# A change to a kernel

A Trainium2 kernel in Tile for eight cores. Each change is traced through the code before it is run; then its result is given, and at the end why.

## The inputs

From the reference program:

~~~python
D_MODEL = 2048
BATCH = 1
SEQ = 512
DEPTH = 1
N_MIXERS = 4
N_HEADS = 16
HEAD_DIM = D_MODEL // N_HEADS
MLA_HEADS = 16
MLA_Q_LORA = 512
MLA_KV_LORA = 512
MLA_NOPE = 128
MLA_ROPE = 64
MLA_V = 128
ROPE_THETA = 10000.0
HGRN_EXPAND = 128
HGRN_HEADS = D_MODEL // HGRN_EXPAND
HGRN_KDIM = HGRN_EXPAND
HGRN_VDIM = D_MODEL // HGRN_HEADS
HGRN_CHUNK = 64
Q_BLOCK = 128
MOBA_BLOCK = 256
MOBA_TOPK = 3
MOBA_Q_CHUNK = 16
D_FF = 4 * D_MODEL
ALPHA = float((2 * DEPTH) ** 0.25)
BETA = float((8 * DEPTH) ** -0.25)
LN_EPS = 1e-5
RMS_EPS = 1e-6
N_MLA_LAYERS = len(range(0, DEPTH, N_MIXERS))
N_HGRN_LAYERS = len(range(1, DEPTH, N_MIXERS))
N_SB_LAYERS = len(range(2, DEPTH, N_MIXERS))
N_MOBA_LAYERS = len(range(3, DEPTH, N_MIXERS))
kernel_name = "hybrid_mla_hgrn2_stickbreak_moba_deepnorm"
F32 = jnp.float32
_drawn_inputs = setup_float32
def setup_float32(seed: int = 0) -> dict:
    key = jax.random.key(0)
    ks = jax.random.split(key, 20)
    def dense(k, shape, fan_in, scale=1.0):
        return jax.random.normal(k, shape, F32) * (scale * fan_in ** -0.5)
    def gain(k, shape):
        return 1.0 + 0.05 * jax.random.normal(k, shape, F32)
    D = D_MODEL
    mla_in_w = MLA_Q_LORA + MLA_KV_LORA + MLA_ROPE
    return {
        "x": jax.random.normal(ks[0], (BATCH, SEQ, D), F32),
        "mla_w_in": dense(ks[1], (N_MLA_LAYERS, D, mla_in_w), D),
        "mla_q_norm": gain(ks[2], (N_MLA_LAYERS, MLA_Q_LORA)),
        "mla_kv_norm": gain(ks[3], (N_MLA_LAYERS, MLA_KV_LORA)),
        "mla_w_uq": dense(ks[4], (N_MLA_LAYERS, MLA_Q_LORA, MLA_HEADS * (MLA_NOPE + MLA_ROPE)), MLA_Q_LORA),
        "mla_w_ukv": dense(ks[5], (N_MLA_LAYERS, MLA_KV_LORA, MLA_HEADS * (MLA_NOPE + MLA_V)), MLA_KV_LORA),
        "mla_w_o": dense(ks[6], (N_MLA_LAYERS, MLA_HEADS * MLA_V, D), MLA_HEADS * MLA_V, BETA),
        "hgrn_w_in": dense(ks[7], (N_HGRN_LAYERS, D, 4 * D), D),
        "hgrn_lb_logits": 0.1 * jax.random.normal(ks[8], (DEPTH, D), F32),
        "hgrn_o_norm": gain(ks[9], (N_HGRN_LAYERS, D)),
        "hgrn_w_o": dense(ks[10], (N_HGRN_LAYERS, D, D), D, BETA),
        "sb_w_in": dense(ks[11], (N_SB_LAYERS, D, 3 * D), D),
        "sb_w_o": dense(ks[12], (N_SB_LAYERS, D, D), D, BETA),
        "moba_w_in": dense(ks[13], (N_MOBA_LAYERS, D, 3 * D), D),
        "moba_w_o": dense(ks[14], (N_MOBA_LAYERS, D, D), D, BETA),
        "ln_g": gain(ks[15], (DEPTH, 2, D)),
        "ln_b": 0.02 * jax.random.normal(ks[16], (DEPTH, 2, D), F32),
        "mlp_w1": dense(ks[17], (DEPTH, D, D_FF), D),
        "mlp_w2": dense(ks[18], (DEPTH, D_FF, D), D_FF, BETA),
    }
def setup_float32(seed=0):
    import zlib
    import numpy as np
    out = dict(_drawn_inputs(seed))
    spreads = {}
    factors = {'mla_q_norm': 8.0, 'mla_kv_norm': 8.0}
    for name, (base, spread) in spreads.items():
        noise = np.random.default_rng([zlib.crc32(name.encode()), seed]).standard_normal(out[name].shape)
        drawn = base * np.exp(spread * noise) if base else spread * noise
        out[name] = __import__('jax').numpy.asarray(drawn.astype(out[name].dtype))
    for name, factor in factors.items():
        out[name] = (out[name] * factor).astype(out[name].dtype)
    return out
def setup_inputs():
    return {k: jnp.asarray(v).astype(jnp.bfloat16) for k, v in setup_float32(0).items()}
~~~

## The kernel

This version passes the check below. Parts that the changes do not touch are left out, as marked.

~~~python
from functools import partial
import ml_dtypes
import numpy as np
import concourse.bass as bass
from concourse import mybir
BF = mybir.dt.bfloat16
F32 = mybir.dt.float32
F16 = mybir.dt.float16
ACT = mybir.ActivationFunctionType
ALU = mybir.AluOpType
AX = mybir.AxisListType
ET = mybir.EngineType
G8 = [list(range(8))]
ALPHA = float(2 ** 0.25)
LN_EPS = 1e-5
RMS_EPS = 1e-6
SCALE = float(192 ** -0.5)
CORES = ("core_a", "core_b", "hbm")
def input_shard_spec():
    return {
        "x": (None, "core_a", None),
        "mla_w_uq": (None, None, CORES),
        "mla_w_ukv": (None, None, CORES),
        "mla_w_o": (None, None, CORES),
        "mlp_w1": (None, None, CORES),
        "mlp_w2": (None, CORES, None),
    }
def rope_tables():
    inv = 1.0 / (10000.0 ** (np.arange(0, 64, 2, dtype=np.float32) / np.float32(64)))
    ang = np.arange(512, dtype=np.float32)[:, None] * inv[None, :].astype(np.float32)
    c, s = np.cos(ang).T, np.sin(ang).T
    return c, s
def kernel(tc, ins, outs):
# ... lines 34 to 41 left out
    ):
        def bank(dt=F32, n=512):
            return pp.tile([128, n], dt, name="bank", tag="bank")
        def sb(shape, dt, name, tag=None):
            return wp.tile(shape, dt, name=name, **({"tag": tag} if tag else {}))
# ... lines 47 to 50 left out
        bf = ml_dtypes.bfloat16
        blk_np = ((pr[:, None] // 8 == pr[None, :] // 8) / 2048.0).astype(np.float32)
        sel8_np = (pr[None, :] % 8 == np.arange(8)[:, None]).astype(bf)
        rc, rs = rope_tables()
        tab_np = np.stack([rc, rs], 1).astype(np.float16)
# ... lines 56 to 61 left out
        nc.vector.memset(ones[:], 1.0)
        ident = sb([128, 128], BF, "ident")
        nc.gpsimd.affine_select(out=ident[:], in_=ones[:], compare_op=ALU.is_equal, fill=0.0, base=0, pattern=[[-1, 128]], channel_multiplier=1)
        permq = sb([128, 128], BF, "permq")
        iv, pv = (a[:].rearrange("p (a s j) -> p a s j", a=2, s=2) for a in (ident, permq))
        mask = sb([128, 128], BF, "mask")
        nc.gpsimd.affine_select(out=mask[:], in_=junk[:, 0:128], compare_op=ALU.is_ge, fill=-1e30, base=0, pattern=[[-1, 128]], channel_multiplier=1)
        xs = [sb([128, 2048], BF, f"x{t}", f"yb{t}") for t in range(2)]
        win = sb([128, 16, 256], BF, "win", "hid")
        wrope = sb([128, 16, 16], BF, "wrope")
        w_in = ins["mla_w_in"][0].rearrange("(k p) c -> p k c", p=128)
        tabd = nc.inline_tensor(tab_np)
        for t in range(2):
            nc.sync.dma_start(out=xs[t][:], in_=x[0, t * 128:(t + 1) * 128, :])
        for i in range(4):
            nc.sync.dma_start(out=win[:, 4 * i:4 * i + 4, :], in_=w_in[:, 4 * i:4 * i + 4, bass.ds(quarter * 256, 256)])
        vec = sb([40, 128], BF, "vec")
        vecO = sb([2, 128], BF, "vecO")
        rows = lambda a: a.rearrange("(k p) -> k p", p=128)
        nc.scalar.dma_start(out=vec[0:4, :], in_=rows(ins["mla_q_norm"][0]))
        nc.scalar.dma_start(out=vec[4:8, :], in_=rows(ins["mla_kv_norm"][0]))
        nc.scalar.dma_start(out=vec[8:24, :], in_=rows(ins["ln_g"][0, 0]))
        nc.scalar.dma_start(out=vec[24:40, :], in_=rows(ins["ln_b"][0, 0]))
        wuq = sb([128, 4, 384], BF, "wuq", "wuq")
        nc.sync.dma_start(out=wuq[:], in_=ins["mla_w_uq"][0].rearrange("(k p) c -> p k c", p=128))
        nc.sync.dma_start(out=wrope[:], in_=w_in[:, :, bass.ds(quarter * 16 + 1024, 16)])
        tab32 = sb([32, 2, 512], F16, "tab32", "obuf")
        nc.sync.dma_start(out=tab32[:], in_=tabd[:])
        ktab = sb([128, 2, 2, 64], F16, "ktab", "rowsT")
        ktabd = nc.inline_tensor(ktab_np)
        nc.sync.dma_start(out=ktab[:], in_=ktabd[:])
        wkv = sb([128, 4, 512], BF, "wkv", "wkv")
        nc.sync.dma_start(out=vecO[:], in_=rows(ins["ln_g"][0, 0])[bass.ds(pid * 2, 2), :])
        def const(shape, dt, name, arr, tag=None):
            t = sb(shape, dt, name, tag)
            d = nc.inline_tensor(arr, name=name + "_d")
            nc.gpsimd.dma_start(out=t[:], in_=d[:])
            return t
        sel8 = const([8, 128], BF, "sel8", sel8_np)
        gbs = sb([8, 4, 256], BF, "gbs")
        for i, n in enumerate(("ln_g", "ln_b")):
            nc.gpsimd.dma_start(out=gbs[:, i::2, :], in_=ins[n][0].rearrange("i (b f) -> b i f", b=8))
        rep = const([32, 2, 128], F16, "rep", rep_np)
        epsr = sb([128, 1], F32, "epsr")
        nc.vector.memset(epsr[:], RMS_EPS)
        epsl = sb([128, 1], F32, "epsl")
        nc.vector.memset(epsl[:], LN_EPS)
        big = sb([128, 4 * 2048], BF, "big")
        ag1 = [big[:, i * 2048:(i + 1) * 2048].bitcast(F16).rearrange("p (r f) -> p r f", r=8) for i in range(2)]
        krw = big[:, 4096:4352].bitcast(F16).rearrange("p (r f) -> p r f", r=8)
        xcT = sb([128, 2, 512], BF, "xcT")
        oT = [[sb([128, 8, 256], BF, f"oT{H}{h}") for h in range(2)] for H in range(2)]
        zTx = [sb([128, 8, 258], BF, f"zT0{c}") for c in range(2)]
        zT = [[a[:, :, 0:256] for a in zTx], [a[:] for a in oT[0]]]
        ob = [zT[t // 2][t % 2] for t in range(4)]
        rq = sb([128, 8, 2], F32, "rq")
        rx = [sb([128, 8, 4], F32, f"rx{H}") for H in range(2)]
        nN = oT[1][0][:, 0:4, :]
        shared = [big[:], xcT[:], rq[:]] + [b[:] for q in oT for b in q] + [a for a in zT[0]] + [b[:] for b in rx]
        wo = sb([128, 16, 256], BF, "wo")
        w1 = sb([128, 16, 1024], BF, "w1")
        w2 = sb([128, 8, 2048], BF, "w2")
        wor = ins["mla_w_o"][0].rearrange("(k p) c -> p k c", p=128)
        w1r = ins["mlp_w1"][0].rearrange("(k p) c -> p k c", p=128)
        w2r = ins["mlp_w2"][0].rearrange("(k p) c -> p k c", p=128)
        with (
            tc.collective(replica_groups=G8, shared_outs=shared, sems=32) as cc,
            tc.manual_schedule(engines={ET.PE, ET.Activation, ET.DVE, ET.Pool, ET.SP}),
        ):
            S = iter(cc.sems)
            def send(dst, src, how, **kw):
                s = next(S)
                inc = cc.remote_dma_broadcast_einops(dst, src, remote_sem=s, **how, **kw)
                return lambda: cc.wait_inc(s, inc, acquire=[dst])
            AG = {"repeat": "R p f -> S p R f"}
            arrive = {}
            def gate(dst, src):
                nc.vector.tensor_copy(dst, src)
            for i in range(2):
                nc.gpsimd.tensor_copy(pv[:, :, i], iv[:, :, 1 - i])
            krz = sb([128, 2, 512], F16, "krz")
            nc.gpsimd.memset(krz[:], 0.0)
            def warm(n):
                b = bank()
                for i in range(n):
                    nc.tensor.matmul(b[:], ones[:, 0:128], junk[:], start=True, stop=True)
            warm(7)
            gbx = sb([128, 4, 256], BF, "gbx")
            def gains2():
                for i in range(2):
                    b = bank()
                    nc.tensor.matmul(b[:], sel8[:], gbs[:, 2 * i:2 * i + 2, :].rearrange("p i f -> p (i f)"), start=True, stop=True)
                    nc.scalar.activation(gbx[:, 2 * i:2 * i + 2, :].rearrange("p i f -> p (i f)"), b[:], ACT.Copy, scale=ALPHA if i == 0 else 1.0)
            xT = sb([128, 16, 256], BF, "xT", "xT2")
            for t in range(2):
                for g in range(2):
                    b = bank(BF, 1024)
                    for i in range(8):
                        nc.tensor.transpose(b[:, i * 128:(i + 1) * 128], xs[t][:, (g * 8 + i) * 128:(g * 8 + i + 1) * 128], ident[:])
                    (nc.vector.tensor_copy if g == 0 else nc.scalar.copy)(
                        xT[:, g * 8:(g + 1) * 8, t * 128:(t + 1) * 128], b[:].rearrange("p (k c) -> p k c", k=8))
            bt = bank(BF, 1024)
            nc.tensor.transpose(bt[:, 0:40], vec[:], ident[0:40, 0:40])
            gv = sb([128, 42], F32, "gv")
            nc.vector.tensor_copy(gv[:, 0:40], bt[:, 0:40])
            for c in range(2):
                nc.vector.tensor_copy(zTx[c][:, :, 256:258].rearrange("p k i -> p i k"), gv[:, 8:40].rearrange("p (i k c) -> p c i k", i=2, c=2)[:, c])
            gains2()
            xo = sb([128, 16, 64], BF, "xo", "xo")
            nc.vector.tensor_copy(xo[:], xT[:, :, bass.ds((pid_dve % 4) * 64, 64)])
            p1 = sb([128, 2, 256], F16, "p1", "p1")
            gown = sb([128, 2], F32, "gown")
            nc.vector.tensor_copy(gown[:], gv[:, bass.ds((pid_dve % 4) * 2, 2)])
            sq = sb([128, 2, 256], BF, "sq", "sq")
            hps = [bank(), bank()]
            def mm1(c, ks):
                for k in ks:
                    nc.tensor.matmul(hps[c][:, 0:256], win[:, k, c * 128:(c + 1) * 128], xT[:, k, :], start=k == 0, stop=k == 15)
            def send_h(c):
                nc.scalar.activation(p1[:, c, :], hps[c][:, 0:256], ACT.Copy, scale=gown[:, c:c + 1])
                arrive["ag1", c] = send(ag1[c], p1[:, c, :], AG)
                nc.scalar.activation(sq[:, c, :], hps[c][:, 0:256], ACT.Square)
            mm1(0, range(0, 8))
            mm1(1, range(0, 4))
# ... lines 186 to 188 left out
            send_h(1)
            b = bank()
            for t in range(2):
                for k in range(16):
                    nc.tensor.matmul(b[:, t * 16:(t + 1) * 16], xT[:, k, t * 128:(t + 1) * 128], wrope[:, k, :], start=k == 0, stop=k == 15)
            krp = sb([128, 32], F16, "krp")
            nc.vector.tensor_copy(krp[:], b[:, 0:32])
            arrive["kr"] = send(krw, krp[:], AG)
            for i in range(2):
                nc.gpsimd.tensor_copy(wkv[:, i, 0:1], junk[:, 0:1])
                nc.sync.dma_start(out=wkv[:, i::2, :], in_=ins["mla_w_ukv"][0].rearrange("(k p) c -> p k c", p=128)[:, i::2, :])
            tab = sb([128, 2, 512], F16, "tab", "tab")
            tb = []
# ... lines 202 to 213 left out
            def load_w1(ch, i):
                sl = (slice(None), slice(8 * i, 8 * i + 8), slice(ch * 512, ch * 512 + 512))
                nc.sync.dma_start(out=w1[sl], in_=w1r[sl])
# ... lines 217 to 233 left out
            def token_scales():
                s8 = tp.tile([128, 4, 2], F32, name="s8")
                nc.vector.tensor_tensor(s8[:], rq[:, 0:8:2, :], rq[:, 1:8:2, :], ALU.add)
                nc.scalar.activation(s8[:], s8[:], ACT.Ln, bias=epsr[:], scale=1.0 / 512)
                nc.scalar.activation(rst[:].rearrange("p a b t -> p (a b) t"), s8[:], ACT.Exp, scale=-0.5)
                nc.vector.tensor_scalar(rsq[:], rst[:, :, 0, :], SCALE, None, ALU.mult)
            banks = {}
            def group(key, lhs, rhs, ks):
                if key not in banks:
                    banks[key] = bank()
                for k in ks:
                    nc.tensor.matmul(banks[key][:, 0:256], lhs(k), rhs(k), start=k == 0, stop=k == 3)
            every = (0, 2, 1, 3)
            def q_nope(H, ks=every):
                for h in range(2):
                    group(("qn", H, h), lambda k: wuq[:, k, h * 192:h * 192 + 128], lambda k: lora(0, k, H), ks)
            def q_nope2(H):
                for h in range(2):
                    nc.scalar.copy(qn[:, h, cols(H)], banks["qn", H, h][:, 0:256])
            def q_rope(H, ks=every):
                group(("qr", H), lambda k: wqr[:, k], lambda k: lora(0, k, H), ks)
            def q_rope2(H):
                b = banks["qr", H]
                t1 = tp.tile([128, 256], F32, name="tq0", bufs=1)
                t2 = tp.tile([128, 256], F16, name="tq1", bufs=1)
                nc.vector.tensor_tensor(t2[:], b[:, 0:256], tab[:, 1, cols(H)], ALU.mult)
                nc.vector.tensor_tensor(t1[:], b[:, 0:256], tab[:, 0, cols(H)], ALU.mult)
                banks["tq", H] = t1, t2
            def q_rope3(H):
                t1, t2 = banks["tq", H]
                b = bank()
                nc.tensor.matmul(b[:, 0:256], permq[:], t2[:], start=True, stop=True)
                nc.vector.tensor_tensor(qr[:, cols(H)], b[:, 0:256], t1[:], ALU.add)
            rks = {}
            dgk = {}
            def k_scale(H, eng):
                for t in range(2):
                    dgk[H, t] = tp.tile([128, 128], F16, name="dgk", bufs=4)
                    eng.tensor_scalar(dgk[H, t][:], ident[:], rst[:, H, 1, t:t + 1], None, ALU.mult)
            def k_scale2(H):
                b = bank()
                for t in range(2):
                    nc.tensor.matmul(b[:, t * 128:(t + 1) * 128], ones[:], dgk[H, t][:], start=True, stop=True)
                rks[H] = tp.tile([128, 256], F32, name="rk")
                nc.scalar.copy(rks[H][:], b[:, 0:256])
            def k_nope(H, ks=every):
                for h in range(2):
                    group(("kn", H, h), lambda k: wkv[:, k, h * 256:h * 256 + 128], lambda k: lora(1, k, H), ks)
            def k_nope2(H):
                for h in range(2):
                    nc.vector.tensor_tensor(kn[:, h, cols(H)], banks["kn", H, h][:, 0:256], rks[H][:], ALU.mult)
            rot = {}
            def k_rope(H, eng):
                raw = krw[:, H * 4:H * 4 + 4, :].rearrange("p q c -> p (q c)")
                if H == 0:
# ... lines 289 to 300 left out
            def k_rope2(H):
                b = bank()
                for t in range(2):
                    nc.tensor.matmul(b[:, t * 128:(t + 1) * 128], rot[H][:, t].rearrange("p h c -> p (h c)"), ident[:], start=True, stop=True)
                for h in range(2):
                    p = slice(h * 64, h * 64 + 64)
                    nc.scalar.copy(krz[p, h, cols(H)], b[p, 0:256])
            def values(H, ts=range(2)):
                for t in ts:
                    b = bank()
                    for k in range(4):
                        nc.tensor.matmul(b[:, 0:256], lora(1, k, H)[:, t * 128:(t + 1) * 128],
                                         wkv[:, k, :].rearrange("p (h s c) -> p s h c", h=2, s=2)[:, 1], start=k == 0, stop=k == 3)
                    nc.scalar.activation(vv[:, H * 2 + t, :], b[:, 0:256], ACT.Copy, scale=rst[:, H, 1, t:t + 1])
# ... lines 315 to 317 left out
            def att1(h, t):
                n = (t + 1) * 128
                H = t // 2
# ... lines 321 to 324 left out
                nm = tp.tile([128, 1], F32, name="nm", bufs=3)
                nc.vector.reduce_max(nm[:], b[:, 0:n], AX.X, negate=True)
                nms = tp.tile([128, 1], F32, name="nms", bufs=3)
                r = rsq[:, H, t % 2:t % 2 + 1]
                nc.vector.tensor_tensor(nms[:], nm[:], r, ALU.mult)
                P = tp.tile([128, 512], F16, name="P", bufs=4)
                l = tp.tile([128, 1], F32, name="l", bufs=4)
                nc.scalar.activation(P[:, 0:n], b[:, 0:n], ACT.Exp, bias=nms[:], scale=r, accum_out=l[:])
                att[h, t] = P, l
            def att_d(h, t):
                P, l = att[h, t]
                rl = tp.tile([128, 1], F32, name="rl", bufs=4)
                nc.vector.reciprocal(rl[:], l[:])
                dg = tp.tile([128, 128], F16, name="dg", bufs=4)
                nc.vector.tensor_scalar(dg[:], ident[:], rl[:], None, ALU.mult)
                att[h, t] = P, dg
            def att2(h, ts, copy):
                b = bank()
                n = 0
                for t in ts:
                    P, dg = att[h, t]
                    for k in range(t + 1):
                        nc.tensor.matmul(b[:, n:n + 128], P[:, k * 128:(k + 1) * 128], dg[:], start=True, stop=True)
                        n += 128
                PT = tp.tile([128, 512], F16, name="PT", bufs=4)
                copy(PT[:, 0:n], b[:, 0:n])
                n = 0
                for t in ts:
                    att[h, t] = PT[:, n:n + (t + 1) * 128]
                    n += (t + 1) * 128
            def att3(h, t):
                PT = att[h, t]
                H = t // 2
                if t % 2 == 0:
                    po[H, h] = bank()
                o = po[H, h][:, (t % 2) * 128:(t % 2) * 128 + 128]
                for k in range(t + 1):
                    nc.tensor.matmul(o, vv[:, k, h * 128:(h + 1) * 128], PT[:, k * 128:(k + 1) * 128], start=k == 0, stop=k == t)
                if t % 2 == 1:
                    nc.scalar.copy(obuf[:, H, h, :], po[H, h][:, 0:256])
                    arrive["o", H, h] = send(oT[H][h][:], obuf[:, H, h, :], AG)
            py = {}
            xg = sb([128, 2, 512], F32, "xg")
            def residual1():
                arrive["xc"]()
                for c in range(2):
                    nc.vector.tensor_scalar(xg[:, c, :], xcT[:, c, :], gv[:, 40 + c:41 + c], ALPHA, ALU.mult, ALU.mult)
            def proj(H, h):
                for c in range(2):
                    if h == 0:
                        py[H, c] = bank()
                    for R in range(8):
                        nc.tensor.matmul(py[H, c][:, 0:256], wo[:, 2 * R + h, c * 128:(c + 1) * 128], oT[H][h][:, R, :],
                                         start=h == 0 and R == 0, stop=h == 1 and R == 7)
# ... lines 379 to 381 left out
            def resid(H):
                cols = slice(H * 256, H * 256 + 256)
                for c in range(2):
                    nc.vector.scalar_tensor_tensor(zg[:, c, cols], py[H, c][:, 0:256], gv[:, 40 + c:41 + c], xg[:, c, cols], ALU.mult, ALU.add)
                    arrive["z", H, c] = send(zT[H][c], zg[:, c, cols], AG)
            def resid2(H):
                cols = slice(H * 256, H * 256 + 256)
                for c in range(2):
                    nc.vector.scalar_tensor_tensor(z[:, c, cols], xcT[:, c, cols], ALPHA, py[H, c][:, 0:256], ALU.mult, ALU.add)
                    nc.scalar.activation(zs[:, c, cols], z[:, c, cols], ACT.Square)
            def stats(H):
                b = bank()
                for t in range(2):
                    m = slice(H * 256 + t * 128, H * 256 + t * 128 + 128)
                    for i, src in enumerate((z, zs)):
                        for c in range(2):
                            nc.tensor.matmul(b[:, t * 2 + i:t * 2 + i + 1], src[:, c, m], ones[:, 0:1], start=c == 0, stop=c == 1)
                nc.vector.tensor_copy(st[:, H, :], b[:, 0:4])
                arrive["st", H] = send(rx[H][:], st[:, H, :], AG)
            mr = sb([128, 2, 2, 4], F32, "mr")
            msB = sb([128, 2, 2, 256], F16, "msB", "tab")
            dgm = sb([128, 2, 2, 128], F16, "dgm", "rowsT")
            def stats2(H):
                arrive["st", H]()
                s4 = tp.tile([128, 2, 2], F32, name="s4")
                nc.vector.tensor_reduce(s4[:].rearrange("p a b -> p (a b)"), rx[H][:].rearrange("p r f -> p f r"), AX.X, ALU.add)
                mean = mr[:, H, :, 0]
                nc.vector.tensor_scalar(mean, s4[:, :, 0], 1.0 / 2048, None, ALU.mult)
                m2 = tp.tile([128, 2], F32, name="m2")
                nc.vector.tensor_tensor(m2[:], mean, mean, ALU.mult)
                var = tp.tile([128, 2], F32, name="var")
                nc.vector.scalar_tensor_tensor(var[:], s4[:, :, 1], 1.0 / 2048, m2[:], ALU.mult, ALU.subtract)
                lv = tp.tile([128, 2], F32, name="lv")
                nc.scalar.activation(lv[:], var[:], ACT.Ln, bias=epsl[:])
                nc.scalar.activation(mr[:, H, :, 3], lv[:], ACT.Exp, scale=0.5)
                nc.scalar.activation(mr[:, H, :, 1], lv[:], ACT.Exp, scale=-0.5)
                nc.scalar.activation(mr[:, H, :, 2], lv[:], ACT.Exp, scale=-1.0)
                for i in range(2):
                    for t in range(2):
                        nc.vector.tensor_scalar(dgm[:, i, t, :], ident[:], mr[:, H, t, 3 * i:3 * i + 1], 2.0 * i - 1.0, ALU.mult, ALU.mult)
            def stats3(H):
                b = bank()
                for i in range(2):
                    for t in range(2):
                        nc.tensor.matmul(b[:, i * 256 + t * 128:i * 256 + t * 128 + 128], ones[:], dgm[:, i, t, :], start=True, stop=True)
                nc.scalar.copy(msB[:, H].rearrange("p i c -> p (i c)"), b[:])
            cs = sb([128, 8, 2], F32, "cs")
            hid = sb([128, 8, 512], BF, "hid", "hid")
            pm = {}
            def up(H, g, c, Rs=range(8), hook=None):
                fs = range(4 * g, 4 * g + 4)
                n = 258 if H == 0 else 256
                src = zTx[c] if H == 0 else zT[1][c]
                if c == 0:
                    if Rs[0] == 0:
                        for f in fs:
                            pm[H, f] = bank()
                    for R in Rs:
                        for f in fs:
                            nc.tensor.matmul(pm[H, f][:, 0:n], w1[:, 2 * R, f * 128:(f + 1) * 128], src[:, R, :], start=R == 0, stop=False)
                    return
                for f in fs:
                    for R in range(8):
                        nc.tensor.matmul(pm[H, f][:, 0:n], w1[:, 2 * R + 1, f * 128:(f + 1) * 128], src[:, R, :], start=False, stop=R == 7)
                    if H == 0:
                        nc.vector.tensor_copy(cs[:, f, :], pm[H, f][:, 256:258])
                    if hook and f < fs[2]:
                        continue
                    if hook and f == fs[2]:
                        hook()
                        finish(H, f - 2)
                        finish(H, f - 1)
                    finish(H, f)
            def finish(H, f):
                t1 = tp.tile([128, 256], F32, name="t1")
                nc.vector.scalar_tensor_tensor(t1[:], msB[:, H, 0, :], cs[:, f, 0:1], pm[H, f][:, 0:256], ALU.mult, ALU.add)
                t2 = tp.tile([128, 256], BF, name="t2")
                nc.vector.scalar_tensor_tensor(t2[:], msB[:, H, 1, :], cs[:, f, 1:2], t1[:], ALU.mult, ALU.add)
                rl = tp.tile([128, 256], BF, name="relu", bufs=2)
                nc.scalar.activation(rl[:], t2[:], ACT.Relu)
                nc.gpsimd.tensor_tensor(hid[:, f, H * 256:H * 256 + 256], rl[:], rl[:], ALU.mult)
            def normed(H):
                for t in range(2):
                    b = bank(BF, 1024)
                    for c in range(2):
                        nc.tensor.transpose(b[:, c * 128:(c + 1) * 128], z[:, c, H * 256 + t * 128:H * 256 + t * 128 + 128], ident[:])
                    nc.vector.tensor_scalar(nn[:, H * 2 + t, :], b[:, 0:256], mr[:, H, t, 0:1], mr[:, H, t, 1:2], ALU.subtract, ALU.mult)
            ah = sb([128, 4, 256], BF, "ah", "xo")
            def residual2():
                w = send(nN, nn, {"rearrange": "R (S j) t f -> S (j R) t f"})
                w()
                bc = lambda i: gbx[:, i:i + 1, :].to_broadcast([128, 4, 256])
                nc.vector.tensor_tensor(ah[:], nN, bc(0), ALU.mult)
                nc.vector.tensor_tensor(ah[:], ah[:], bc(1), ALU.add)
            ybs = {}
            rbh = [[big[:, t * 2048 + hf * 1024:t * 2048 + hf * 1024 + 1024].rearrange("p (r f) -> p r f", r=8) for hf in range(2)] for t in range(4)]
            rbq = [rbh[3][1].rearrange("p r f -> p (r f)")[:, i * 512:(i + 1) * 512].rearrange("p (r f) -> p r f", r=8) for i in range(2)]
            w2v = w2[:].rearrange("p k (b s f) -> p k s b f", b=8, s=2)
            w2q = w2[:].rearrange("p k (b s q f) -> p k s q b f", b=8, s=2, q=2)
            def down(t, after={}):
                yb = sb([128, 2, 1024], BF, f"yb{t}", ("yb0", "yb1", "xT2")[t % 3])
                s = mr[:, t // 2, t % 2, 2:3]
                how = {"rearrange": "R (S j) (b f) -> S (j b) R f"}
                for c in range(4):
                    hf, bh = c // 2, c % 2
                    fine = t == 3 and hf == 1
                    if fine and bh == 1:
                        for i, (lo, n) in enumerate(((0, 4), (4, 2), (6, 2))):
                            b = bank()
                            for f in range(8):
                                nc.tensor.matmul(b[:, 0:n * 64], hid[:, f, t * 128:(t + 1) * 128], w2q[:, f, 1, 1, lo:lo + n, :], start=f == 0, stop=f == 7)
                            o = yb[:, 1, 512 + lo * 64:512 + lo * 64 + n * 64]
                            if i == 1:
                                nc.vector.tensor_scalar(o, b[:, 0:n * 64], s, None, ALU.mult)
                            else:
                                nc.scalar.activation(o, b[:, 0:n * 64], ACT.Copy, scale=s)
                    else:
                        b = bank()
                        for f in range(8):
                            for g in after.get((c, f), ()):
                                g()
                            w = w2q[:, f, 1, 0] if fine else w2v[:, f, hf, bh * 4:bh * 4 + 4, :]
                            nc.tensor.matmul(b[:], hid[:, f, t * 128:(t + 1) * 128], w, start=f == 0, stop=f == 7)
                        o = yb[:, hf, bh * 512:(bh + 1) * 512]
                        if c % 2 == 0 and not fine:
                            nc.vector.tensor_scalar(o, b[:], s, None, ALU.mult)
                        else:
                            nc.scalar.activation(o, b[:], ACT.Copy, scale=s)
                    if fine:
                        arrive["y", t, 1 + bh] = send(rbq[bh], yb[:, 1, bh * 512:(bh + 1) * 512], how, sizes={"b": 8})
                    elif bh == 1:
                        arrive["y", t, hf] = send(rbh[t][hf], yb[:, hf, :], how, sizes={"b": 8})
            fin = {}
            sqj = sb([128, 128], BF, "sqj")
            def norm2a(t, i):
                arrive["y", t, i]()
                if i == 0:
                    fin[t] = tp.tile([128, 256], F32, name="z2"), tp.tile([128, 3, 2], F32, name="s6")
                z2, s6 = fin[t]
                if t == 3:
                    n = slice(0, 128) if i == 0 else slice(64 + i * 64, 128 + i * 64)
                    m = 128 if i == 0 else 64
                    b = bank()
                    src = rbh[3][0] if i == 0 else rbq[i - 1]
                    for R in range(8):
                        nc.tensor.matmul(b[:, 0:m], ident[:], src[:, R, :], start=R == 0, stop=False)
                    nc.tensor.matmul(b[:, 0:m], ident[:], ah[:, t, n], start=False, stop=True)
                    nc.vector.tensor_scalar(z2[:, n], b[:, 0:m], 0.0, None, ALU.add, ALU.add, accum_out=s6[:, i, 0:1])
                    nc.vector.scalar_tensor_tensor(sqj[:, 0:m], z2[:, n], 1.0, z2[:, n], ALU.mult, ALU.mult, accum_out=s6[:, i, 1:2])
                else:
                    n = slice(i * 128, i * 128 + 128)
                    nc.vector.tensor_reduce(z2[:, n], rbh[t][i].rearrange("p r f -> p f r"), AX.X, ALU.add)
                    nc.vector.scalar_tensor_tensor(z2[:, n], ah[:, t, n], 1.0, z2[:, n], ALU.mult, ALU.add, accum_out=s6[:, i, 0:1])
                    nc.scalar.activation(sqj[:], z2[:, n], ACT.Square, accum_out=s6[:, i, 1:2])
            def norm2b(t):
                z2, s6 = fin[t]
                ms = bank()
                m = 3 if t == 3 else 2
                for i in range(m):
                    nc.tensor.matmul(ms[:, 0:2], blk[:], s6[:, i, :], start=i == 0, stop=i == m - 1)
                nv = tp.tile([128, 1], F32, name="nv")
                nc.vector.tensor_scalar(nv[:], ms[:, 0:1], ms[:, 0:1], ms[:, 1:2], ALU.mult, ALU.subtract)
                lv = tp.tile([128, 1], F32, name="lv2")
                nc.scalar.activation(lv[:], nv[:], ACT.Ln, bias=epsl[:], scale=-1.0)
                nc.vector.scalar_tensor_tensor(z2[:], z2[:], ms[:, 0:1], gbx[:, 2, :], ALU.subtract, ALU.mult)
                rstd = tp.tile([128, 1], F32, name="rstd")
                nc.scalar.activation(rstd[:], lv[:], ACT.Exp, scale=-0.5)
                of = tp.tile([128, 256], BF, name="of")
                nc.vector.scalar_tensor_tensor(of[:], z2[:], rstd[:], gbx[:, 3, :], ALU.mult, ALU.add)
                if t < 3:
                    arrive["out", t] = send(ob[t], of[:], AG)
                else:
                    for i in range(4):
                        p = slice(i * 32, i * 32 + 32)
                        arrive["out", t, i] = send(ob[t][p], of[p], AG)
            def store(t):
                dst = out[0, t * 128:(t + 1) * 128, :].rearrange("(r j) (b f) -> (j b) r f", r=8, b=8)
                if t < 3:
                    arrive["out", t]()
                    nc.sync.dma_start(out=dst, in_=ob[t])
                else:
                    for i in range(4):
                        p = slice(i * 32, i * 32 + 32)
                        arrive["out", t, i]()
                        nc.sync.dma_start(out=dst[p], in_=ob[t][p])
            A = [(0, 0), (0, 1), (1, 0), (1, 1)]
            B = [(0, 2), (1, 2), (0, 3), (1, 3)]
            act, dve = nc.scalar.copy, nc.vector.tensor_copy
            even, odd = (0, 2), (1, 3)
            arrive["ag1", 0]()
            q_nope(0, even)
            q_rope(0, even)
            arrive["kr"]()
            k_rope(0, nc.gpsimd)
            arrive["ssq"]()
            token_scales()
            k_scale(0, nc.vector)
            arrive["ag1", 1]()
            q_rope(0, odd)
            q_nope(0, odd)
            k_scale2(0)
            k_nope(0, even)
            q_rope2(0)
            q_rope3(0)
            k_rope2(0)
            k_nope(0, odd)
            q_nope2(0)
            k_nope2(0)
            arrive["xc"] = send(xcT[:], xo[:], {"rearrange": "R p (S c) m -> S p c (R m)"})
            nc.gpsimd.tensor_copy(w1[:, 0, 0:1], junk[:, 0:1])
            load_w1(0, 0)
            k_rope(1, nc.gpsimd)
            k_scale(1, nc.gpsimd)
            blk = const([128, 128], F32, "blk", blk_np)
            values(0, (0,))
            att1(*A[0])
            att1(*A[1])
            att1(*A[2])
            att1(*A[3])
            values(0, (1,))
            k_scale2(1)
            k_rope2(1)
            q_rope(1)
            att_d(*A[0])
            att_d(*A[1])
            q_rope2(1)
            att_d(*A[2])
            att_d(*A[3])
            q_nope(1)
            q_rope3(1)
            att2(0, (0, 1), act)
            att2(1, (0, 1), dve)
            k_nope(1)
            q_nope2(1)
            k_nope2(1)
            for a in A:
                att3(*a)
            gate(w1[:, 8, 0:1], obuf[:, 0, 1, 0:1])
            load_w1(0, 1)
            residual1()
            for a in B:
                att1(*a)
            values(1, (0,))
            arrive["o", 0, 0]()
            proj(0, 0)
            arrive["o", 0, 1]()
            proj(0, 1)
            att_d(*B[0])
# ... lines 630 to 640 left out
            resid2(0)
            arrive["z", 0, 0]()
            up(0, 0, 0, range(0, 3))
            att3(*B[0])
# ... lines 645 to 651 left out
            stats2(0)
            arrive["z", 0, 1]()
            up(0, 0, 1, hook=partial(stats3, 0))
            arrive["o", 1, 0]()
            arrive["o", 1, 1]()
            proj(1, 0)
            proj(1, 1)
# ... lines 659 to 663 left out
            for i in range(4):
                nc.sync.dma_start(out=w2[:, 2 * i:2 * i + 2, :], in_=w2r[:, 2 * i:2 * i + 2, :])
            up(0, 1, 0, range(5, 8))
            stats2(1)
            up(0, 1, 1, hook=partial(stats3, 1))
            arrive["z", 1, 0]()
            up(1, 0, 0)
            normed(0)
            normed(1)
            residual2()
            arrive["z", 1, 1]()
            up(1, 0, 1)
            up(1, 1, 0)
            up(1, 1, 1)
            down(0)
            for t in range(3):
                down(t + 1, {(0, 4): (partial(norm2a, t, 0),), (1, 2): (partial(norm2a, t, 1),), (2, 4): (partial(norm2b, t), partial(store, t))})
            norm2a(3, 0)
            norm2a(3, 1)
            norm2a(3, 2)
            norm2b(3)
            store(3)
~~~

## The check

Each version is built for the chip and then run in the instruction-level simulator with its race detector on. The run must end, and the outputs must be finite and agree with the reference within bounds. A version can fail by a data race, a semaphore race, a deadlock, NaN or inf, wrong values, a read of memory that it has not written, or a refusal by the build. The simulator fills memory that was never written with NaN and refuses most reads of bytes that still belong to an earlier tile. Tile gives a tile its slot at its first write; tiles of one tag take their slots in the order in which the code first writes them, while other ready work may be reordered; a deadlock over slots is found when the kernel is built.

## Change 1, to the kernel above

~~~diff
--- before.py
+++ after.py
@@ -116,7 +116,8 @@
         ob = [zT[t // 2][t % 2] for t in range(4)]
         rq = sb([128, 8, 2], F32, "rq")
         rx = [sb([128, 8, 4], F32, f"rx{H}") for H in range(2)]
-        nN = oT[1][0][:, 0:4, :]
+        nN = oT[1][0][:, 0:3, :]
+        nN3 = oT[1][0][0:64, 4:6, :]
         shared = [big[:], xcT[:], rq[:]] + [b[:] for q in oT for b in q] + [a for a in zT[0]] + [b[:] for b in rx]
         wo = sb([128, 16, 256], BF, "wo")
         w1 = sb([128, 16, 1024], BF, "w1")
@@ -125,7 +126,7 @@
         w1r = ins["mlp_w1"][0].rearrange("(k p) c -> p k c", p=128)
         w2r = ins["mlp_w2"][0].rearrange("(k p) c -> p k c", p=128)
         with (
-            tc.collective(replica_groups=G8, shared_outs=shared, sems=32) as cc,
+            tc.collective(replica_groups=G8, shared_outs=shared, sems=40) as cc,
             tc.manual_schedule(engines={ET.PE, ET.Activation, ET.DVE, ET.Pool, ET.SP}),
         ):
             S = iter(cc.sems)
@@ -466,104 +467,125 @@
                     for c in range(2):
                         nc.tensor.transpose(b[:, c * 128:(c + 1) * 128], z[:, c, H * 256 + t * 128:H * 256 + t * 128 + 128], ident[:])
                     nc.vector.tensor_scalar(nn[:, H * 2 + t, :], b[:, 0:256], mr[:, H, t, 0:1], mr[:, H, t, 1:2], ALU.subtract, ALU.mult)
-            ah = sb([128, 4, 256], BF, "ah", "xo")
+            ah = sb([128, 3, 256], BF, "ah", "xo")
+            ah3 = sb([64, 2, 256], BF, "ah3")
             def residual2():
-                w = send(nN, nn, {"rearrange": "R (S j) t f -> S (j R) t f"})
-                w()
-                bc = lambda i: gbx[:, i:i + 1, :].to_broadcast([128, 4, 256])
-                nc.vector.tensor_tensor(ah[:], nN, bc(0), ALU.mult)
-                nc.vector.tensor_tensor(ah[:], ah[:], bc(1), ALU.add)
+                ws = [send(nN, nn[:, 0:3, :], {"rearrange": "R (S j) t f -> S (j R) t f"})]
+                for u in range(2):
+                    ws.append(send(nN3[:, u], nn[u * 64:u * 64 + 64, 3, :], {"rearrange": "R (S j) f -> S (j R) f"}))
+                for w in ws:
+                    w()
+                for dst, src, n in ((ah[:], nN, 3), (ah3[:], nN3, 2)):
+                    bc = lambda i: gbx[0:dst.shape[0], i:i + 1, :].to_broadcast([dst.shape[0], n, 256])
+                    nc.vector.tensor_tensor(dst, src, bc(0), ALU.mult)
+                    nc.vector.tensor_tensor(dst, dst, bc(1), ALU.add)
             ybs = {}
             rbh = [[big[:, t * 2048 + hf * 1024:t * 2048 + hf * 1024 + 1024].rearrange("p (r f) -> p r f", r=8) for hf in range(2)] for t in range(4)]
-            rbq = [rbh[3][1].rearrange("p r f -> p (r f)")[:, i * 512:(i + 1) * 512].rearrange("p (r f) -> p r f", r=8) for i in range(2)]
             w2v = w2[:].rearrange("p k (b s f) -> p k s b f", b=8, s=2)
             w2q = w2[:].rearrange("p k (b s q f) -> p k s q b f", b=8, s=2, q=2)
+            def evac(o, b, scale, eng):
+                if eng is nc.scalar:
+                    eng.activation(o, b, ACT.Copy, scale=scale)
+                else:
+                    eng.tensor_scalar(o, b, scale, None, ALU.mult)
             def down(t, after={}):
                 yb = sb([128, 2, 1024], BF, f"yb{t}", ("yb0", "yb1", "xT2")[t % 3])
                 s = mr[:, t // 2, t % 2, 2:3]
-                how = {"rearrange": "R (S j) (b f) -> S (j b) R f"}
                 for c in range(4):
                     hf, bh = c // 2, c % 2
-                    fine = t == 3 and hf == 1
-                    if fine and bh == 1:
-                        for i, (lo, n) in enumerate(((0, 4), (4, 2), (6, 2))):
-                            b = bank()
-                            for f in range(8):
-                                nc.tensor.matmul(b[:, 0:n * 64], hid[:, f, t * 128:(t + 1) * 128], w2q[:, f, 1, 1, lo:lo + n, :], start=f == 0, stop=f == 7)
-                            o = yb[:, 1, 512 + lo * 64:512 + lo * 64 + n * 64]
-                            if i == 1:
-                                nc.vector.tensor_scalar(o, b[:, 0:n * 64], s, None, ALU.mult)
-                            else:
-                                nc.scalar.activation(o, b[:, 0:n * 64], ACT.Copy, scale=s)
-                    else:
+                    b = bank()
+                    for f in range(8):
+                        for g in after.get((c, f), ()):
+                            g()
+                        nc.tensor.matmul(b[:], hid[:, f, t * 128:(t + 1) * 128], w2v[:, f, hf, bh * 4:bh * 4 + 4, :], start=f == 0, stop=f == 7)
+                    evac(yb[:, hf, bh * 512:(bh + 1) * 512], b[:], s, nc.scalar if bh else nc.vector)
+                    if bh == 1:
+                        arrive["y", t, hf] = send(rbh[t][hf], yb[:, hf, :], {"rearrange": "R (S j) (b f) -> S (j b) R f"}, sizes={"b": 8})
+            rs3 = sb([128, 2], F32, "rs3")
+            rb3 = [[big[0:64, 6144 + q * 1024:7168 + q * 1024].rearrange("p (r h f) -> p r h f", r=8, h=2) for q in range(2)],
+                   [oT[1][1][0:64, 4 * q:4 * q + 4, :].rearrange("p a f -> p (a f)").rearrange("p (r h f) -> p r h f", r=8, h=2) for q in range(2)]]
+            def scales3():
+                for u in range(2):
+                    for h in range(2):
+                        nc.vector.tensor_copy(rs3[h * 64:h * 64 + 64, u:u + 1], mr[u * 64:u * 64 + 64, 1, 1, 2:3])
+            def down3(after={}):
+                yb = sb([128, 2, 2, 512], BF, "yb3", "yb0")
+                for c in range(4):
+                    u, q = c // 2, c % 2
+                    lo = 0
+                    for i, n in enumerate((4, 2, 2) if c == 3 else (8,)):
                         b = bank()
                         for f in range(8):
-                            for g in after.get((c, f), ()):
-                                g()
-                            w = w2q[:, f, 1, 0] if fine else w2v[:, f, hf, bh * 4:bh * 4 + 4, :]
-                            nc.tensor.matmul(b[:], hid[:, f, t * 128:(t + 1) * 128], w, start=f == 0, stop=f == 7)
-                        o = yb[:, hf, bh * 512:(bh + 1) * 512]
-                        if c % 2 == 0 and not fine:
-                            nc.vector.tensor_scalar(o, b[:], s, None, ALU.mult)
-                        else:
-                            nc.scalar.activation(o, b[:], ACT.Copy, scale=s)
-                    if fine:
-                        arrive["y", t, 1 + bh] = send(rbq[bh], yb[:, 1, bh * 512:(bh + 1) * 512], how, sizes={"b": 8})
-                    elif bh == 1:
-                        arrive["y", t, hf] = send(rbh[t][hf], yb[:, hf, :], how, sizes={"b": 8})
+                            if i == 0:
+                                for g in after.get((c, f), ()):
+                                    g()
+                            for h in range(2):
+                                nc.tensor.matmul(b[h * 64:h * 64 + 64, 0:n * 64], hid[:, f, 384 + u * 64:448 + u * 64], w2q[:, f, h, q, lo:lo + n, :], start=f == 0, stop=f == 7)
+                        evac(yb[:, u, q, lo * 64:(lo + n) * 64], b[:, 0:n * 64], rs3[:, u:u + 1], nc.vector if i == 1 or c in (0, 2) else nc.scalar)
+                        lo += n
+                    ws = [send(rb3[u][q][:, :, h, :], yb[h * 64:h * 64 + 64, u, q, :], {"rearrange": "R (S j) (b f) -> S (j b) R f"}, sizes={"b": 8}) for h in range(2)]
+                    arrive["y3", u, q] = lambda ws=ws: [w() for w in ws]
             fin = {}
-            sqj = sb([128, 128], BF, "sqj")
+            sqj = sb([128, 128], BF, "sqj", "p1")
             def norm2a(t, i):
                 arrive["y", t, i]()
                 if i == 0:
                     fin[t] = tp.tile([128, 256], F32, name="z2"), tp.tile([128, 3, 2], F32, name="s6")
                 z2, s6 = fin[t]
-                if t == 3:
-                    n = slice(0, 128) if i == 0 else slice(64 + i * 64, 128 + i * 64)
-                    m = 128 if i == 0 else 64
+                n = slice(i * 128, i * 128 + 128)
+                nc.vector.tensor_reduce(z2[:, n], rbh[t][i].rearrange("p r f -> p f r"), AX.X, ALU.add)
+                nc.vector.scalar_tensor_tensor(z2[:, n], ah[:, t, n], 1.0, z2[:, n], ALU.mult, ALU.add, accum_out=s6[:, i, 0:1])
+                nc.scalar.activation(sqj[:], z2[:, n], ACT.Square, accum_out=s6[:, i, 1:2])
+                if i == 1:
+                    nc.vector.tensor_tensor(s6[:, 2, :], s6[:, 0, :], s6[:, 1, :], ALU.add)
+            def norm3a(u, q):
+                arrive["y3", u, q]()
+                if q == 0:
+                    fin[3 + u] = tp.tile([128, 256], F32, name="z2"), tp.tile([128, 3, 2], F32, name="s6")
+                z2, s6 = fin[3 + u]
+                piece = lambda a: a.rearrange("p (h q f) -> p h q f", h=2, q=2)[:, :, q, :]
+                zq, aq = piece(z2[0:64, :]), piece(ah3[:, u, :])
+                sj = sqj[0:64, :].rearrange("p (h f) -> p h f", h=2)
+                if u == 0:
+                    nc.vector.tensor_reduce(zq, rb3[u][q].rearrange("p r h f -> p h f r"), AX.X, ALU.add)
+                    nc.vector.scalar_tensor_tensor(zq, aq, 1.0, zq, ALU.mult, ALU.add, accum_out=s6[0:64, q, 0:1])
+                else:
                     b = bank()
-                    src = rbh[3][0] if i == 0 else rbq[i - 1]
+                    bq = b[0:64, 0:128]
                     for R in range(8):
-                        nc.tensor.matmul(b[:, 0:m], ident[:], src[:, R, :], start=R == 0, stop=False)
-                    nc.tensor.matmul(b[:, 0:m], ident[:], ah[:, t, n], start=False, stop=True)
-                    nc.vector.tensor_scalar(z2[:, n], b[:, 0:m], 0.0, None, ALU.add, ALU.add, accum_out=s6[:, i, 0:1])
-                    nc.vector.scalar_tensor_tensor(sqj[:, 0:m], z2[:, n], 1.0, z2[:, n], ALU.mult, ALU.mult, accum_out=s6[:, i, 1:2])
-                else:
-                    n = slice(i * 128, i * 128 + 128)
-                    nc.vector.tensor_reduce(z2[:, n], rbh[t][i].rearrange("p r f -> p f r"), AX.X, ALU.add)
-                    nc.vector.scalar_tensor_tensor(z2[:, n], ah[:, t, n], 1.0, z2[:, n], ALU.mult, ALU.add, accum_out=s6[:, i, 0:1])
-                    nc.scalar.activation(sqj[:], z2[:, n], ACT.Square, accum_out=s6[:, i, 1:2])
+                        nc.tensor.matmul(bq, ident[0:64, 0:64], rb3[u][q][:, R].rearrange("p h f -> p (h f)"), start=R == 0, stop=False)
+                    nc.tensor.matmul(bq, ident[0:64, 0:64], aq, start=False, stop=True)
+                    nc.vector.tensor_scalar(zq, bq.rearrange("p (h f) -> p h f", h=2), 0.0, None, ALU.add, ALU.add, accum_out=s6[0:64, q, 0:1])
+                nc.vector.scalar_tensor_tensor(sj, zq, 1.0, zq, ALU.mult, ALU.mult, accum_out=s6[0:64, q, 1:2])
             def norm2b(t):
                 z2, s6 = fin[t]
-                ms = bank()
-                m = 3 if t == 3 else 2
-                for i in range(m):
-                    nc.tensor.matmul(ms[:, 0:2], blk[:], s6[:, i, :], start=i == 0, stop=i == m - 1)
-                nv = tp.tile([128, 1], F32, name="nv")
-                nc.vector.tensor_scalar(nv[:], ms[:, 0:1], ms[:, 0:1], ms[:, 1:2], ALU.mult, ALU.subtract)
-                lv = tp.tile([128, 1], F32, name="lv2")
-                nc.scalar.activation(lv[:], nv[:], ACT.Ln, bias=epsl[:], scale=-1.0)
-                nc.vector.scalar_tensor_tensor(z2[:], z2[:], ms[:, 0:1], gbx[:, 2, :], ALU.subtract, ALU.mult)
-                rstd = tp.tile([128, 1], F32, name="rstd")
-                nc.scalar.activation(rstd[:], lv[:], ACT.Exp, scale=-0.5)
+                p = slice(0, 128) if t < 3 else slice(0, 64)
+                ms = bank()[p]
+                for i in ((2,) if t < 3 else (0, 1)):
+                    nc.tensor.matmul(ms[:, 0:2], blk[p, p], s6[p, i, :], start=i != 1, stop=i != 0)
+                nv = tp.tile([128, 1], F32, name="nv")[p]
+                nc.vector.tensor_scalar(nv, ms[:, 0:1], ms[:, 0:1], ms[:, 1:2], ALU.mult, ALU.subtract)
+                lv = tp.tile([128, 1], F32, name="lv2")[p]
+                nc.scalar.activation(lv, nv, ACT.Ln, bias=epsl[p], scale=-1.0)
+                nc.vector.scalar_tensor_tensor(z2[p], z2[p], ms[:, 0:1], gbx[p, 2, :], ALU.subtract, ALU.mult)
+                rstd = tp.tile([128, 1], F32, name="rstd")[p]
+                nc.scalar.activation(rstd, lv, ACT.Exp, scale=-0.5)
                 of = tp.tile([128, 256], BF, name="of")
-                nc.vector.scalar_tensor_tensor(of[:], z2[:], rstd[:], gbx[:, 3, :], ALU.mult, ALU.add)
+                nc.vector.scalar_tensor_tensor(of[p], z2[p], rstd, gbx[p, 3, :], ALU.mult, ALU.add)
+                for i, (p, d) in enumerate(pieces(t)):
+                    arrive["out", t, i] = send(d, of[p], AG)
+            def pieces(t):
                 if t < 3:
-                    arrive["out", t] = send(ob[t], of[:], AG)
-                else:
-                    for i in range(4):
-                        p = slice(i * 32, i * 32 + 32)
-                        arrive["out", t, i] = send(ob[t][p], of[p], AG)
+                    return [(slice(0, 128), ob[t])]
+                if t == 3:
+                    return [(slice(0, 64), ob[3][0:64])]
+                return [(slice(i * 32, i * 32 + 32), ob[3][64 + i * 32:96 + i * 32]) for i in range(2)]
             def store(t):
-                dst = out[0, t * 128:(t + 1) * 128, :].rearrange("(r j) (b f) -> (j b) r f", r=8, b=8)
-                if t < 3:
-                    arrive["out", t]()
-                    nc.sync.dma_start(out=dst, in_=ob[t])
-                else:
-                    for i in range(4):
-                        p = slice(i * 32, i * 32 + 32)
-                        arrive["out", t, i]()
-                        nc.sync.dma_start(out=dst[p], in_=ob[t][p])
+                lo, n = (t * 128, 128) if t < 3 else (384 + (t - 3) * 64, 64)
+                dst = out[0, lo:lo + n, :].rearrange("(r j) (b f) -> (j b) r f", r=8, b=8)
+                for i, (p, d) in enumerate(pieces(t)):
+                    arrive["out", t, i]()
+                    nc.sync.dma_start(out=dst[p], in_=d)
             A = [(0, 0), (0, 1), (1, 0), (1, 1)]
             B = [(0, 2), (1, 2), (0, 3), (1, 3)]
             act, dve = nc.scalar.copy, nc.vector.tensor_copy
@@ -610,8 +632,8 @@
             q_nope(1)
             q_rope3(1)
             att2(0, (0, 1), act)
+            k_nope(1)
             att2(1, (0, 1), dve)
-            k_nope(1)
             q_nope2(1)
             k_nope2(1)
             for a in A:
@@ -676,10 +698,16 @@
             up(1, 1, 0)
             up(1, 1, 1)
             down(0)
-            for t in range(3):
-                down(t + 1, {(0, 4): (partial(norm2a, t, 0),), (1, 2): (partial(norm2a, t, 1),), (2, 4): (partial(norm2b, t), partial(store, t))})
-            norm2a(3, 0)
-            norm2a(3, 1)
-            norm2a(3, 2)
-            norm2b(3)
-            store(3)
+            hooks = lambda t: {(0, 4): (partial(norm2a, t, 0),), (1, 2): (partial(norm2a, t, 1),), (2, 4): (partial(norm2b, t), partial(store, t))}
+            for t in range(2):
+                down(t + 1, hooks(t))
+            scales3()
+            h3 = hooks(2)
+            h3[2, 6] = (partial(norm3a, 0, 0),)
+            h3[3, 1] = (partial(norm3a, 0, 1),)
+            h3[3, 6] = (partial(norm2b, 3), partial(store, 3))
+            down3(h3)
+            norm3a(1, 0)
+            norm3a(1, 1)
+            norm2b(4)
+            store(4)
~~~

### Trace

1. The diff, hunk by hunk.
- `nN` shrinks to slots 0:3 of `oT[1][0]`; `nN3` is `oT[1][0][0:64, 4:6, :]`.
- `sems` goes from 32 to 40.
- `ah` becomes [128,3,256]; `ah3` [64,2,256] is new; `residual2` makes three sends.
- `rbq` goes; `evac` is factored out; `down` loses its fine branch.
- `rs3`, `rb3`, `scales3` and `down3` are new: tile 3 becomes two 64-row halves `u`, each with column quarters `q` and PSUM partition halves `h`.
- `sqj` moves to tag `"p1"`; `norm2a` adds s6[:,2]; `norm3a` is new; `norm2b`, `pieces` and `store` take t = 3 and 4 on 64 partitions.
- `k_nope(1)` moves ahead of `att2(1, (0, 1), dve)`.
- The tail calls `scales3`, `down3`, `norm3a`, `norm2b(4)`, `store(4)`.

2. Semaphores. Old sends: ag1 2, kr 1, ssq 1 (its send is left out), xc 1, o 4, z 4, st 2, nN 1, y 9, out 7, which is 32 and agrees with the old constant. New: the first fifteen stay (2+1+1+1+4+4+2), then nN 3, y 6, y3 4·2 = 8, out 3+1+2 = 6, total 38. `next(S)` stops at 38 of 40, and each send still has its own semaphore, so no increment of one send can satisfy another's wait.

3. `residual2`. For u = 1 the source is `nn[64:128, 3, :]`; with `"R (S j) f -> S (j R) f"`, 64 rows give S = 8, j = 8, and the destination has 64 partitions of 256 columns, which is `nN3[:, 1]`. Slots 0:3 and 4:6 do not overlap. Could a peer still be reading `oT[1][0]` in `proj(1, 0)`? Each of the three sends carries an `nn` slot (2 or 3) that comes from `mr` of H = 1, which needs `arrive["st", 1]` from every core; those statistics come from `py[1, c]`, finished only after both projections. The write is ordered after the read. Both operands of the `ah3` products start at partition 0, on 64 partitions.

4. Where `rb3` lands. u = 0 uses big[0:64, 6144:8192], the old rows of tile 3; `rbh[2]` ends at 6144 and `ag1` at 4096. u = 1 uses oT[1][1][0:64], slots 0:4 and 4:8. Is anything there still needed? Its only printed reader is `proj(1, 1)`. The sender's `yb` depends on `hid` of H = 1, hence on `z` arrivals that every peer sends after its own `proj(1, 1)`. That closes the remote overwrite.

5. `down3` matmuls. c = 0: u = 0, q = 0, n = 8; h = 0 writes b[0:64, 0:512] and h = 1 writes b[64:128, 0:512], with lhsT hid columns 384:448. c = 2: columns 448:512. c = 3: pieces (lo,n) = (0,4), (4,2), (6,2), each with a new bank. The two groups are interleaved in one bank, each with `start=f == 0`. Does the second start erase the first's bits? The Trainium skill's PSUM page says the cleared region is the bank by the 32-partition quadrants written; h = 0 covers quadrants 0–1 and h = 1 covers 2–3. Each accumulates separately. All rows 0:127 are used in both, so these are column tiles, not row tiles. A start at output partition 64 is one of the positions the TensorE page permits; that the builder derives the position from the output slice is not printed.

6. Scales. `mr[u*64:u*64+64, 1, 1, 2:3]` is the old `s` for t = 3. Row p of half u sits at PSUM partitions p and 64+p, and `rs3` column u receives that scale at both halves. All four copies precede `down3`, so no partition of `rs3` is unwritten at `evac`. Each copy has one input, starting at partition 0 or 64.

7. Column and row mapping. `w2q` splits each core's 256 columns as s·128 + q·64 + f, with s = h. `rb3[u][q][:, :, h, :]` is [64, 8, 64]; the source [64, 512] through `"R (S j) (b f) -> S (j b) R f"` gives 8·8 = 64 partitions and f = 64. `piece` in `norm3a` views z2 and ah3 as (h q f) and takes q: the same offsets h·128 + q·64. `ah3` partition j·8+R agrees with (j b) since b is the column owner. Values line up.

8. `norm3a`. u = 0 reduces the r axis of [64,2,64,8] into [64,2,64]. u = 1 accumulates eight identity matmuls, then `aq` with `stop=True`; `aq` is [64,2,64] against a 128-column output, a pairing like the 2-D output against 3-D `w2v` in the matmuls before the change. Over q = 0 and 1 all 256 columns of z2 rows 0:64 are written, as are s6[0:64, 0:2]. `norm2b(3)` and `(4)` read exactly those.

9. `norm2b`. For t < 3, i = 2 has start and stop both true, and s6[:,2] is written in `norm2a` at i == 1. For t ≥ 3, i = 0 is (start, not stop) and i = 1 is (not start, stop). blk[0:64, 0:64] keeps whole groups of eight. A dropped tile handle, as in `bank()[p]`, has a working precedent in `att[h, t] = PT[...]`.

10. Does the new DVE add close a cycle? DVE waits for ACT's Square of (t,1), which waits for an earlier DVE result; ACT entries before it are earlier evacuations of banks whose matmuls precede on PE or, like the Square of (t,0) and `norm2b`'s Ln and Exp, wait for earlier DVE results. In `down3`, `norm3a(0, 0)` at (2,6) waits for sends issued at c = 0, and `norm3a(0, 1)` at (3,1) for those of c = 1. `norm2b(3)` on PE at (3,6) waits for DVE work that precedes the c = 3 evacuations. Only earlier items are awaited, on peers too.

11. Slots. yb3 takes `"yb0"` as before, after the y[0] sends. `sqj` is 256 bytes in the 1024-byte p1 slot, first written in `norm2a(0, 0)`, long after the ag1 sends; other users of that tag, if any, are on left-out lines. DVE writes `sqj` in `norm3a` after ACT, a WAW on one tile that Tile tracks. Growth is about 1 KiB for `ah3`, less the old `sqj`; the total cannot be formed.

12. Output. t = 3 goes to ob[3][0:64], t = 4 to 64:96 and 96:128. `ob[3]` is `oT[0][1]`, read by `up(1, ·, 1)`; the out sends depend on y3 data from every core, each computed after its `up`. `store(4)` reads rows 448:512 as (j b), r = 8, j = 8, matching S j. Both stores use disjoint partitions.

13. The `k_nope(1)` move. The banks in order become att2(0), kn, kn, att2(1). If eight slots rotate, att2(1) reuses `k_rope2`'s bank, already copied by ACT. DVE order stays the att2 copy, then `k_nope2`; inputs `wkv`, `lora` and `rks[1]` are unaffected.

14. Weighing. No step leaves a fault standing. The riskiest new access is the remote write into oT[1][1], closed by the dependency of `yb` on `z` that peers send after `proj(1, 1)`; next are the column-tiled writes at PSUM partition 64, closed by the quadrant rule. What remains is a builder objection to the tile position or to space. The forecast is a pass.

Verdict before the run: it passes the check (chance of passing: 79 in 100).

### Result

The version passed the check.

## Why change 1 passed

A near version failed with a data race:

~~~text
concourse.bass_interp.WorkerRaceCondition: Worker process crashed during simulation: 1 (exit code 1), 2 (exit code 1), 3 (exit code 1), 4 (exit code 1), 5 (exit code 1), 6 (exit code 1), 7 (exit code 1), 8 (exit code 1)
Worker 1 raised bass_rust.RaceCondition: Multi-core race on oT00_159: prior op issued by core 0, current op issued by core 4 (detected on core 0)
WRITE(oT00_159) without proper synchronization with prior op READ(oT00_159) that updates DMAHW5_88 to 64, but this WRITE only waited on DMAHW5_88 >= 48. The prior op is SDMA packets on HWDGE queue of SP (qSPDynamicHW) engines 0,1,2,3,4,5,6,7,8,9,10,11,12,13,14,15 (#25 on engine 0).
[cut]
~~~

From that version to this one:

~~~diff
--- before.py
+++ after.py
@@ -580,5 +580,5 @@
                 if t == 3:
                     return [(slice(0, 64), ob[3][0:64])]
-                return [(slice(i * 32, i * 32 + 32), oT[0][0][i * 32:i * 32 + 32]) for i in range(2)]
+                return [(slice(i * 32, i * 32 + 32), ob[3][64 + i * 32:96 + i * 32]) for i in range(2)]
             def store(t):
                 lo, n = (t * 128, 128) if t < 3 else (384 + (t - 3) * 64, 64)
~~~

What separates this version from the near one is the destination of the last output pieces. `pieces(4)` returns `ob[3][64 + i * 32:96 + i * 32]`. Since `ob` is built from `zT[t // 2][t % 2]`, `ob[3]` is `oT[0][1]`, `ob[2]` is `oT[0][0]`, and tile 3's first half goes to `ob[3][0:64]`. Partitions 64 to 127 of `oT[0][1]` are therefore read by no earlier store, and its earlier readers, `proj(0, 1)` and `up(1, ·, 1)`, precede the y3 data that the output depends on.

The near version sent those pieces to `oT[0][0][i * 32:i * 32 + 32]`, which is `ob[2]`. `store(2)` reads all of it with `nc.sync.dma_start(out=dst[p], in_=d)`. The message shows that pair: a remote write to `oT00_159`, issued by core 4 and detected on core 0, against an earlier read by SDMA packets on the SP queue; the write had waited only for `DMAHW5_88 >= 48` where the read raises it to 64. That the read is `store(2)` is likely; the message names no line.

The rule, from the message and the code: a peer's write into a shared buffer must be ordered after this core's DMA read of the same bytes. No peer's output send depends on this core's store being complete: the `cc.wait_inc` behind `arrive` makes this core's own later accesses of the acquired buffer wait for the data, and tells no peer when a read here has ended.

On a chip. No chip run of this version is shown, and a pass in the simulator leaves that open.

The trace in hindsight. The forecast was right. Step 12 decided it, but only partly: it cleared `ob[3]` against `up(1, ·, 1)` and found the partitions of `store(3)` and `store(4)` disjoint, which covers the read by `store(3)`; it did not say that `store(2)` reads another buffer, `ob[2]`, and a write into that buffer is the risk the near run shows. Step 14 ranks "the remote write into oT[1][1]" as riskiest; the near run failed on `oT00_159`, the output destination.

Step 2 counts one ssq send on a left-out line; the printed `send` lines give 31 only if every helper runs for all its cases, and some of those calls, such as the calls of `resid` and `stats`, are on left-out lines too, so that part of the count is inferred. Step 11 left the `"p1"` tag's other users and the space total open, and step 5 the builder's tile position; the pass settles these for the build and simulator. Step 13's rotation of eight slots is a guess, since the pool's `bufs` is not printed.

To carry over. When remote output pieces are moved to another shared buffer, list the stores whose DMAs read that buffer and check that each peer's write waits for their completion, or that the partitions differ.
